# A change to a kernel

A Trainium2 kernel in Tile for eight cores. Each change is traced through the code before it is run; then its result is given, and at the end why.

## The inputs

From the reference program:

~~~python
D_MODEL = 1024
BATCH = 1
SEQ = 256
DEPTH = 2
N_EVEN = (DEPTH + 1) // 2
N_ODD = DEPTH // 2
D_FF = 2816
N_MOD = 9
EPS = 1e-6
ATT_HEADS = 4
ATT_QK_DIM = 64
ATT_V_DIM = 2 * ATT_QK_DIM
QK_COLS = ATT_HEADS * 2 * ATT_QK_DIM
ATT_WIDTH = ATT_HEADS * ATT_V_DIM
Q_BLOCK = 128
POOL_WINDOWS = (2, 4, 8, 16)
POOL_GROUPS = len(POOL_WINDOWS)
POOL_WIDTH = D_MODEL // 2
POOL_GROUP_DIM = POOL_WIDTH // POOL_GROUPS
AB_IN_WIDTH = 2 * QK_COLS + ATT_WIDTH + POOL_WIDTH
MIX_WIDTH = ATT_WIDTH + POOL_WIDTH
CONV_WIDTH = D_MODEL
CONV_K = 3
kernel_name = "hybrid_diffattn_pool_shortconv_macaron_adaln"
_drawn_inputs = setup_float32
def setup_float32(seed: int = 0) -> dict:
    key = jax.random.key(0)
    ks = jax.random.split(key, 24)
    f32 = jnp.float32
    def nrm(k, shape, scale):
        return jax.random.normal(k, shape, f32) * scale
    D = D_MODEL
    return {
        "x": nrm(ks[0], (BATCH, SEQ, D), 1.0),
        "c": nrm(ks[1], (BATCH, D), 1.0),
        "norm_g": 1.0 + nrm(ks[2], (DEPTH, 3, D), 0.05),
        "w_ada": nrm(ks[3], (DEPTH, D, N_MOD * D), D ** -0.5),
        "b_ada": nrm(ks[4], (DEPTH, N_MOD * D), 0.02),
        "ffn_wg": nrm(ks[5], (DEPTH, 2, D, D_FF), D ** -0.5),
        "ffn_wu": nrm(ks[6], (DEPTH, 2, D, D_FF), D ** -0.5),
        "ffn_wd": nrm(ks[7], (DEPTH, 2, D_FF, D), D_FF ** -0.5),
        "w_in_ab": nrm(ks[8], (N_EVEN, D, AB_IN_WIDTH), D ** -0.5),
        "qk_norm_g": 1.0 + nrm(ks[9], (N_EVEN, 2, ATT_QK_DIM), 0.05),
        "lambda_q1": nrm(ks[10], (N_EVEN, ATT_QK_DIM), 0.1),
        "lambda_k1": nrm(ks[11], (N_EVEN, ATT_QK_DIM), 0.1),
        "lambda_q2": nrm(ks[12], (N_EVEN, ATT_QK_DIM), 0.1),
        "lambda_k2": nrm(ks[13], (N_EVEN, ATT_QK_DIM), 0.1),
        "subln_g": 1.0 + nrm(ks[14], (N_EVEN, ATT_V_DIM), 0.05),
        "pool_w": nrm(ks[15], (N_EVEN, POOL_GROUPS, POOL_GROUP_DIM, POOL_GROUP_DIM), POOL_GROUP_DIM ** -0.5),
        "pool_scale": 1.0 + nrm(ks[16], (N_EVEN, POOL_WIDTH), 0.1),
        "w_out_ab": nrm(ks[17], (N_EVEN, MIX_WIDTH, D), MIX_WIDTH ** -0.5),
        "w_in_c": nrm(ks[18], (N_ODD, D, 3 * CONV_WIDTH), D ** -0.5),
        "conv_w": nrm(ks[19], (N_ODD, CONV_K, CONV_WIDTH), CONV_K ** -0.5),
        "w_out_c": nrm(ks[20], (N_ODD, CONV_WIDTH, D), CONV_WIDTH ** -0.5),
    }
def setup_float32(seed=0):
    import zlib
    import numpy as np
    out = dict(_drawn_inputs(seed))
    spreads = {}
    factors = {'qk_norm_g': 4.14, 'lambda_q1': 8.0, 'lambda_q2': 3.016, 'subln_g': 2.844}
    for name, (base, spread) in spreads.items():
        noise = np.random.default_rng([zlib.crc32(name.encode()), seed]).standard_normal(out[name].shape)
        drawn = base * np.exp(spread * noise) if base else spread * noise
        out[name] = __import__('jax').numpy.asarray(drawn.astype(out[name].dtype))
    for name, factor in factors.items():
        out[name] = (out[name] * factor).astype(out[name].dtype)
    return out
def setup_inputs():
    return {k: jnp.asarray(v).astype(jnp.bfloat16) for k, v in setup_float32(0).items()}
~~~

## The kernel

This version passes the check below. Parts that the changes do not touch are left out, as marked.

~~~python
import math
import numpy as np
import ml_dtypes
import concourse.bass as bass
from concourse import mybir
BF = mybir.dt.bfloat16
F32 = mybir.dt.float32
ALU = mybir.AluOpType
AF = mybir.ActivationFunctionType
AX = mybir.AxisListType
GROUPS = [list(range(8))]
ALL = ("core_a", "core_b", "hbm")
EPS = 1e-6
LAM_INIT = 0.8 - 0.6 * math.exp(-0.3 * 0)
NEG = -1e30
ENG = mybir.EngineType
C_MASK, C_MSA, C_MSB, C_MPB, C_BLK, C_STK, C_END = 0, 256, 320, 384, 448, 576, 640
def _const_tables():
    tab = np.zeros((8, 128, C_END), np.float32)
    p = np.arange(128)[:, None]
    for pid in range(8):
        h, j = pid // 2, pid % 2
# ... lines 23 to 48 left out
def kernel(tc, ins, outs):
    nc = tc.nc
    pid = nc.sync.partition_id()
# ... lines 52 to 54 left out
    tab_d = nc.inline_tensor(tab_np, name="core_tab")
    id_d = nc.inline_tensor(id_np, name="ident_tab")
    with tc.sbuf_pool(name="wt", bufs=1) as W, tc.sbuf_pool(name="sb", bufs=2) as S, \
# ... lines 58 to 60 left out
        V, A, T = nc.vector, nc.scalar, nc.tensor
        mm = T.matmul
        ld = nc.sync.dma_start
        sync_dep = mybir.DependencyInfo(mybir.DependencyClass.Sync, mybir.DependencyReason.DATA)
        wa = [W.tile([128, 9216], BF, name=f"wa{l}") for l in range(2)]
        wg = {(l, f): W.tile([128, 8, 352], BF, name=f"wg{l}{f}") for l in range(2) for f in range(2)}
        wu = {(l, f): W.tile([128, 8, 352], BF, name=f"wu{l}{f}") for l in range(2) for f in range(2)}
        wd = {(l, f): W.tile([128, 3, 1024], BF, name=f"wd{l}{f}") for l in range(2) for f in range(2)}
        wqk = W.tile([128, 8, 2, 128], BF, name="wqk")
        wvu = W.tile([128, 8, 2, 128], BF, name="wvu")
        wpool = W.tile([128, 128], BF, name="wpool")
        woab = W.tile([128, 8, 128], BF, name="woab")
        wc = W.tile([128, 8, 3, 128], BF, name="wc")
        woc = W.tile([128, 8, 128], BF, name="woc")
        pieces = []
        def piece(us, out, in_):
            pieces.append((us, out, in_))
        def p_up(key, w, src):
            for q in range(4):
                piece(0.54, w[key][:, 2 * q:2 * q + 2, :],
                      ins[src][key[0], key[1], q * 256:q * 256 + 256].rearrange("(t p) n -> p t n", p=128))
        def p_dn(l, f):
            for k in range(3):
                rows = 128 if k < 2 else 96
                piece(0.78, wd[l, f][0:rows, k, :], ins["ffn_wd"][l, f, k * 128:k * 128 + rows])
        def p_ada(l, i0, i1):
            for i in range(i0, i1):
                piece(0.78, wa[l][:, i * 1024:i * 1024 + 1024],
                      ins["w_ada"][l, bass.ds(pid * 128, 128), i * 1024:i * 1024 + 1024])
        wab = ins["w_in_ab"][0].rearrange("(t p) (c n) -> p t c n", p=128, c=4)
        wcv = ins["w_in_c"][0].rearrange("(t p) (c n) -> p t c n", p=128, c=3)
        p_up((0, 0), wu, "ffn_wu")
        p_dn(0, 0)
        p_ada(0, 2, 5)
        def p_sq(dst, src):
            for q in range(2):
                piece(0.73, dst[:, 4 * q:4 * q + 4], src[:, 4 * q:4 * q + 4])
        for ci in (1, 0, 2, 3):
            p_sq((wqk if ci < 2 else wvu)[:, :, ci % 2, :], wab[:, :, ci, bass.ds(h128, 128)])
        piece(0.2, wpool[:], ins["pool_w"][0, 0])
        p_ada(0, 5, 9)
# ... lines 102 to 110 left out
        for ci in (1, 2, 0):
            p_sq(wc[:, :, ci, :], wcv[:, :, ci, bass.ds(pid * 128, 128)])
        p_sq(woc[:], ins["w_out_c"][0].rearrange("(t p) n -> p t n", p=128))
        p_up((1, 1), wg, "ffn_wg")
        p_up((1, 1), wu, "ffn_wu")
        p_dn(1, 1)
        def feed(depth):
            ds = []
            for i, (t, out, in_) in enumerate(pieces):
                d = ld(out=out, in_=in_)
                k = 4 if i < 10 else depth
                if len(ds) >= k:
                    tc.add_manual_dep(d.ins, ds[-k].ins.name, sync_dep, reason="load pacing")
                ds.append(d)
        ad = A.dma_start
        pd = nc.gpsimd.dma_start
        c8 = W.tile([128, 8], BF, name="c8")
        ad(out=c8[:], in_=ins["c"].rearrange("o (p t) -> p (o t)", t=8))
        xr = W.tile([128, 2, 128], BF, name="xr")
        ad(out=xr[:], in_=ins["x"][0].rearrange("(b p) f -> p b f", p=128))
        idt = W.tile([128, 128], BF, name="idt")
        ad(out=idt[:], in_=id_d[:])
        gpid = nc.gpsimd.partition_id()
        pr1 = W.tile([32, 128], BF, name="pr1")
        pr2 = W.tile([32, 128], BF, name="pr2")
        V.memset(pr1[:], 0.0)
        V.memset(pr2[:], 0.0)
        pd(out=pr1[18:24, :], in_=ins["norm_g"].rearrange("l s p -> (l s) p"))
        pd(out=pr1[0:18, :], in_=ins["b_ada"].rearrange("l (i m p) -> (l i) (m p)", i=9, m=8)[:, bass.ds(gpid * 128, 128)])
        w0c = W.tile([128, 8, 2, 128], BF, name="w0c")
        w0v = ins["w_ada"][0].rearrange("(p t) (i m n) -> p t i (m n)", t=8, i=9, m=8)
        for i in range(2):
            ld(out=w0c[:, :, i, :], in_=w0v[:, :, i, bass.ds(pid * 128, 128)])
        for q in range(2):
            ld(out=wg[0, 0][:, 4 * q:4 * q + 4, :],
               in_=ins["ffn_wg"][0, 0, q * 512:q * 512 + 512].rearrange("(t p) n -> p t n", p=128))
        ccol = W.tile([128, 1], BF, name="ccol")
        tab = W.tile([128, C_END], BF, name="tab")
        pieces.insert(4, (0.05, ccol[:], ins["c"].rearrange("o p -> p o")[bass.ds(pid * 128, 128), :]))
        pieces.insert(11, (0.4, tab[:], tab_d[bass.ds(pid, 1), :, :].rearrange("o p f -> (o p) f")))
        pd(out=pr2[0:3, :], in_=ins["conv_w"][0])
        pd(out=pr2[3:4, :], in_=ins["pool_scale"][:, :])
        pd(out=pr2[4:5, :], in_=ins["subln_g"][:, :])
        for s in range(2):
            pd(out=pr2[5:7, s * 64:s * 64 + 64], in_=ins["qk_norm_g"][0])
        for i, n in enumerate(("lambda_q1", "lambda_k1", "lambda_q2", "lambda_k2")):
            pd(out=pr2[7 + i:8 + i, 0:64], in_=ins[n][:, :])
        feed(3)
        ident = idt[:]
        blk = tab[:, C_BLK:C_BLK + 128]
        wide = W.tile([128, 512], BF, name="wide")
        V.memset(wide[:], 1.0)
        ones = wide[:, 0:128]
        def warm(dst, n):
            d = dst.rearrange("p a b -> p (a b)") if len(dst.shape) == 3 else dst
            for _ in range(n):
                mm(d, ones, wide[:, 0:d.shape[1]], start=True, stop=True)
        negh = W.tile([128, 1], F32, name="negh")
        V.memset(negh[:], -0.5)
        epst = W.tile([128, 1], F32, name="epst")
        V.memset(epst[:], EPS)
        early = W.tile([128, 64], BF, name="early")
        V.tensor_copy(early[:], wide[:, bass.ds(j64, 64)])
        vbuf = W.tile([128, 258], BF, name="vbuf")
        V.memset(vbuf[:, 0:2], 0.0)
        coef = W.tile([128, 1], F32, name="coef")
        V.memset(coef[:], 1.0)
        class Exchange:
            def __init__(self, stream, dsts):
                self.cm = tc.collective(replica_groups=GROUPS, shared_outs=dsts, sems=len(dsts), stream=stream)
                self.cc, self.i = self.cm.__enter__(), 0
            def send(self, dst, src, kind, pattern):
                r = self.cc.sems[self.i]
                self.i += 1
                inc = self.cc.remote_dma_broadcast_einops(dst, src, remote_sem=r, **{kind: pattern})
                self.cc.wait_inc(r, inc, acquire=[dst])
                if self.i == len(self.cc.sems):
                    self.cm.__exit__(None, None, None)
        ex = [None]
        def allgather(dst, src):
            ex[0].send(dst, src, "repeat", "R p f -> S p R f")
        def alltoall(dst, src):
            ex[0].send(dst, src, "rearrange", "R p S f -> S p R f")
        def split(dst_hl, src):
            V.tensor_copy(dst_hl[0], src)
            V.tensor_tensor(dst_hl[1], src, dst_hl[0], ALU.subtract)
        spin = PU.tile([128, 512], F32, tag="u", name="spin")
        warm(spin[:], 8)
        cf = W.tile([128, 9], F32, name="cf")
        A.activation(cf[:, 0:8], c8[:], AF.Silu)
        chl = W.tile([128, 9, 2], BF, name="chl")
        split((chl[:, 0:8, 0], chl[:, 0:8, 1]), cf[:, 0:8])
        par = W.tile([128, 64], F32, name="par")
        identf = W.tile([128, 128], F32, name="identf")
        pt_ps = PM.tile([128, 32], BF, tag="m")
        x32 = W.tile([128, 2, 128], F32, name="x32")
        xps = [PM.tile([128, 128], BF, tag="m", name="xp") for hb in range(2)]
        for hb in range(2):
# ... lines 209 to 213 left out
        modv = [W.tile([128, 9], F32, name=f"modv{l}") for l in range(2)]
        avec, gvec, shv = {}, {}, {}
        def derive(l, i0, i1, tmp):
            def v0():
                V.tensor_tensor(modv[l][:, i0:i1], tmp, par[:, l * 9 + i0:l * 9 + i1], ALU.add)
            def v1():
                for s in range(3):
                    if i0 <= 3 * s + 2 < i1:
                        g = gvec[l, s] = W.tile([128, 1], F32, name=f"g{l}{s}")
                        V.tensor_scalar(g[:], modv[l][:, 3 * s + 2:3 * s + 3], 1.0 if s == 1 else 0.5, None, ALU.mult)
            def v15():
                for s in range(3):
                    if i0 <= 3 * s < i1:
                        v = shv[l, s] = W.tile([128, 2], BF, name=f"sh{l}{s}")
                        V.tensor_copy(v[:, 0:1], modv[l][:, 3 * s:3 * s + 1])
                for s in range(3):
                    if i0 <= 3 * s + 1 < i1:
                        a = avec[l, s] = W.tile([128, 1], F32, name=f"a{l}{s}")
                        V.scalar_tensor_tensor(a[:], modv[l][:, 3 * s + 1:3 * s + 2], 1.0,
                                               par[:, 18 + l * 3 + s:19 + l * 3 + s], ALU.add, ALU.mult)
                v2()
            def v2():
                for s in range(3):
                    if i0 <= 3 * s < i1:
                        v = shv[l, s]
                        V.tensor_tensor(v[:, 1:2], modv[l][:, 3 * s:3 * s + 1], v[:, 0:1], ALU.subtract)
            return [v0, v1, v15]
        def mods_mm(l, i0, i1):
            n = i1 - i0
            ps = PM.tile([128, 8, n, 2], F32, tag="m", name="mods")
            for i in range(n):
                for m in range(8):
                    col = (i0 + i) * 1024 + m * 128
                    mm(ps[:, m, i, :], wa[l][:, col:col + 128], chl[:, 8, :], start=True, stop=True)
            return ps
        def mods_pack(ps, dst, n):
            f = S.tile([128, 8, n], F32, tag=f"msum{n}", bufs=1, name="msum")
            V.tensor_reduce(f[:], ps[:], AX.X, ALU.add)
            V.tensor_copy(dst[:, :, 0:n], f[:])
            V.tensor_tensor(dst[:, :, n:2 * n], f[:], dst[:, :, 0:n], ALU.subtract)
        def mods_get(l, i0, i1, src):
            n = i1 - i0
            tmp = S.tile([128, n], F32, tag=f"mtmp{l}{i0}", bufs=1, name="mtmp")
            def v():
                V.tensor_reduce(tmp[:], src().rearrange("p s (z i) -> p i s z", z=2), AX.XY, ALU.add)
            return [v] + derive(l, i0, i1, tmp[:])
        ST = ("A", "B")
        class Half:
            pass
        nop = lambda: None
# ... lines 264 to 266 left out
        def open_ex(stream, what):
            dsts = []
            for w in what.split():
                if w[0] == "m":
                    dsts.append(mrcv[:])
                    continue
                h = hv["AB".index(w[1])]
                n = w[1]
                if w[0] == "r":
                    h.rn.append((S.tile([128, 8, 136], BF, tag="rcv" + n, name="rcv" + n), 128 + int(w[2:] or 0)))
                    dsts.append(h.rn[-1][0][:, :, 0:h.rn[-1][1]])
                elif w[0] == "y":
                    h.yq.append(S.tile([128, 8, 131], BF, tag="y" + n, name="y" + n))
                    dsts.append(h.yq[-1][:])
                else:
                    h.fin = S.tile([128, 8, 128], BF, tag="y" + n, name="fin" + n)
                    dsts.append(h.fin[:])
            ex[0] = Exchange(stream, dsts)
        def y_sq(hb):
            h = hv[hb]
            h.sq = S.tile([128, 128], BF, tag="sq", name="sq")
            A.activation(h.sq[:], x32[:, hb, :], AF.Square)
        def y_msg(hb, l, s):
            h = hv[hb]
            if h.msg is None:
                h.msg = S.tile([128, 131], BF, tag=f"ymsg{hb}", name="ymsg")
            V.tensor_scalar(h.msg[:, 0:128], x32[:, hb, :], avec[l, s][:], None, ALU.mult)
            V.tensor_copy(h.msg[:, 128:130], shv[l, s][:])
        def y_sum(hb):
            h = hv[hb]
            if h.msg is None:
                h.msg = S.tile([128, 131], BF, tag=f"ymsg{hb}", name="ymsg")
            sp = PM.tile([128, 1], F32, tag="m", name="sp")
            mm(sp[:], h.sq[:], ones[:, 0:1], start=True, stop=True)
            V.tensor_scalar(h.msg[:, 130:131], sp[:], 1.0 / 1024, EPS / 8, ALU.mult, ALU.add)
        def y_send(hb):
            h = hv[hb]
            h.yn = h.yq.pop(0)
            allgather(h.yn[:], h.msg[:])
            h.msg = None
        def norm(hb):
            h = hv[hb]
            h.y = h.yn
            ss = S.tile([128, 1], F32, tag="ss")
            V.tensor_reduce(ss[:], h.y[:, :, 130], AX.X, ALU.add)
            h.rc = S.tile([128, 1], F32, tag=f"rc{hb}")
            nc.gpsimd.tensor_tensor(h.rc[:], ss[:], negh[:], ALU.pow)
        def norm_bcast(hb):
            h = hv[hb]
            rp = PM.tile([128, 128], F32, tag="m")
            mm(rp[:], h.rc[:].broadcast_to([128, 128]), identf[:], start=True, stop=True)
            h.rb = S.tile([128, 128], F32, tag=f"rb{hb}")
            A.copy(h.rb[:], rp[:])
        def rb2(hb, rows, n):
            return hv[hb].rb[0:rows].rearrange("p (o f) -> p o f", o=1).broadcast_to([rows, n, 128])
        bias_t = {(l, f): W.tile([128, 3, 2], F32, name=f"bu{l}{f}") for l in range(2) for f in range(2)}
        def up_mm(l, f, hb, mt, gi, alone=False):
            h = hv[hb]
            n = 130 if hb == 0 else 128
            rows = 128 if mt < 2 else 96
            if gi == 0:
                h.ps[mt] = PU.tile([128, 2, 132], F32, tag="u", name="ups")
            elif alone:
                h.ps[mt] = PM.tile([128, 2, 132], F32, tag="m", name="ups")
            w = (wg, wu)[gi][l, f]
            for k in range(8):
                mm(h.ps[mt][0:rows, 0 if alone else gi, 0:n], w[:, k, mt * 128:mt * 128 + rows], h.y[:, k, 0:n],
                   start=k == 0, stop=k == 7)
        def up_t(l, f, hb, mt, gi=None):
            h = hv[hb]
            rows = 128 if mt < 2 else 96
            b = bias_t[l, f]
            if gi != 1:
                h.t[mt] = S.tile([128, 2, 128], BF, tag="t", bufs=3, name="t")
                h.sg[mt] = S.tile([128, 128], BF, tag="sg", bufs=3, name="sg")
            t, ps = h.t[mt], h.ps[mt]
            def silu():
                A.activation(h.sg[mt][0:rows], t[0:rows, 0, :], AF.Silu, bias=b[0:rows, mt, 0:1])
            if gi is None:
                if hb == 0:
                    V.tensor_reduce(b[0:rows, mt, :], ps[0:rows, :, 128:130], AX.X, ALU.add)
                V.tensor_tensor(t[0:rows], ps[0:rows, :, 0:128], rb2(hb, rows, 2), ALU.mult)
                silu()
            else:
                if hb == 0:
                    V.tensor_reduce(b[0:rows, mt, gi:gi + 1], ps[0:rows, 0, 128:130], AX.X, ALU.add)
                V.tensor_tensor(t[0:rows, gi, :], ps[0:rows, 0, 0:128], h.rb[0:rows], ALU.mult)
                if gi == 0:
                    silu()
        def up_act(l, f, hb, mt):
            h = hv[hb]
            rows = 128 if mt < 2 else 96
            V.scalar_tensor_tensor(h.act[0:rows, mt, :], h.t[mt][0:rows, 1, :], bias_t[l, f][0:rows, mt, 1:2],
                                   h.sg[mt][0:rows], ALU.add, ALU.mult)
        def down(l, f, hb, mods=None, ysum=lambda: None, ysend=lambda: None, nxt=None):
            h = hv[hb]
            w = wd[l, f]
            n = 2 * (mods[2] - mods[1]) if mods else 0
            snd = S.tile([128, 8, 136], BF, tag=f"snd{hb}")
            dn = [PD.tile([128, 4, 128], F32, tag=f"d{q}", name=f"d{q}") for q in range(2)]
            for ks in ((0, 1), (2,)):
                for m in range(8):
                    for k in ks:
                        rows = 128 if k < 2 else 96
                        mm(dn[m // 4][:, m % 4, :], w[0:rows, k, m * 128:m * 128 + 128], h.act[0:rows, k, :],
                           start=k == 0 and m % 4 == 0, stop=k == 2, skip_group_check=True)
                    if k == 1 and m == 3:
                        ysum()
                        ysend()
                if k == 1:
                    if mods:
                        mp = mods_mm(*mods)
                    up_t(l, f, hb, 2, 1)
                    up_act(l, f, hb, 2)
                    if mods:
                        mods_pack(mp, snd[:, :, 128:128 + n], n // 2)
            if nxt is not None:
                norm(nxt)
            A.copy(snd[:, 0:4, 0:128], dn[0][:])
            V.tensor_copy(snd[:, 4:8, 0:128], dn[1][:])
            h.rcv, w_ = h.rn.pop(0)
            assert w_ == 128 + n
            alltoall(h.rcv[:, :, 0:128 + n], snd[:, :, 0:128 + n])
        def update(l, s, hb, ps):
            V.scalar_tensor_tensor(x32[:, hb, :], ps, gvec[l, s][:], x32[:, hb, :], ALU.mult, ALU.add)
        def reduce(hb):
            h = hv[hb]
            h.ups = PM.tile([128, 512], F32, tag="m", name="rd")
            for r in range(8):
                mm(h.ups[:, 0:128], ident, h.rcv[:, r, 0:128], start=r == 0, stop=r == 7)
        def ffn_half(l, f, hb, red, upd, ym, ysum, ysend, opn, g_first=False, mods=None, get=(), hooks=(), nxt=None):
            h = hv[hb]
            h.ps, h.t, h.sg = [None] * 3, [None] * 3, [None] * 3
            h.act = S.tile([128, 3, 128], BF, tag=f"act{hb}")
            hooks, get = list(hooks) + [nop] * 3, list(get) + [nop] * 5
            if g_first:
                norm(hb)
                for mt in range(3):
                    up_mm(l, f, hb, mt, 0)
                norm_bcast(hb)
                for mt in range(3):
                    if mt == 2:
                        up_t(l, f, hb, 2, 0)
                    up_mm(l, f, hb, mt, 1, mt == 2)
                    if mt < 2:
                        up_t(l, f, hb, mt)
                    if mt == 1:
                        up_act(l, f, hb, 0)
                up_act(l, f, hb, 1)
                down(l, f, hb, mods, nxt=nxt)
                return
            up_mm(l, f, hb, 0, 0)
            hooks[0]()
            up_mm(l, f, hb, 0, 1)
            hooks[1]()
            norm_bcast(hb)
            up_t(l, f, hb, 0)
            up_mm(l, f, hb, 1, 0)
            hooks[2]()
            up_mm(l, f, hb, 1, 1)
            get[0]()
            red()
            up_t(l, f, hb, 1)
            get[1]()
            up_act(l, f, hb, 0)
            get[2]()
            upd()
            up_act(l, f, hb, 1)
            get[3]()
            up_mm(l, f, hb, 2, 0)
            ym()
            up_t(l, f, hb, 2, 0)
            up_mm(l, f, hb, 2, 1, True)
            down(l, f, hb, mods, ysum, lambda: (ysend(), opn()), nxt)
        kt = W.tile([128, 2, 128], F32, name="kt")
        vt = W.tile([128, 2, 2, 128], BF, name="vt")
        bqk = W.tile([128, 2], F32, name="bqk")
        bv = W.tile([128, 1], F32, name="bv")
        lam1 = W.tile([128, 1], F32, name="lam1")
        lps = W.tile([128, 2], F32, name="lps")
        le = W.tile([128, 2], F32, name="le")
        gg = W.tile([128, 1], F32, name="gg")
        gs = W.tile([128, 1], F32, name="gs")
        def mix_params1():
            p2 = PM.tile([128, 32], BF, tag="m")
            T.transpose(p2[:], pr2[:], ident[0:32, 0:32])
            V.tensor_copy(par[:, 32:64], p2[:])
            pl = S.tile([128, 2], BF, tag="lam", bufs=1)
            lv = par[:, 39:43].rearrange("p (a b) -> p a b", b=2)
            V.tensor_tensor(pl[:], lv[:, :, 0], lv[:, :, 1], ALU.mult)
            V.tensor_tensor(gg[:], par[:, 37:38], par[:, 38:39], ALU.mult)
            V.tensor_scalar(gs[:], par[:, 36:37], 1.0 - LAM_INIT, None, ALU.mult)
            lp = PM.tile([128, 2], F32, tag="m")
            mm(lp[:], ones, pl[:], start=True, stop=True)
            V.tensor_copy(lps[:], lp[:])
        def mix_params2():
            A.preload_act_table_set("natural_log_exp_and_others")
            A.activation(le[:], lps[:], AF.Exp)
        def mix_params3():
            V.scalar_tensor_tensor(coef[64:128], le[64:128, 1:2], -LAM_INIT, le[64:128, 0:1], ALU.add, ALU.subtract)
            V.tensor_tensor(lam1[:], le[:, 1:2], le[:, 0:1], ALU.subtract)
            V.tensor_scalar(lam1[:], lam1[:], 1.0 - LAM_INIT, None, ALU.add)
        def rs_ln(ss_ps, n, cols, tag):
            lnv = S.tile([128, cols], F32, tag=f"ln{tag}", name="lnv")
            A.activation(lnv[:], ss_ps, AF.Ln, scale=1.0 / n, bias=epst[:])
            return lnv
        def rs_exp(lnv, cols, tag):
            r = S.tile([128, cols], F32, tag=f"rs{tag}", name="rsv")
            A.activation(r[:], lnv[:], AF.Exp, scale=-0.5)
            return r
        def ab_qk(hb, ci, k0=0, k1=8):
            h = hv[hb]
            n = 130 if hb == 0 else 128
            if ci == 1 and k0 == 0:
                h.qk = PU.tile([128, 2, 132], F32, tag="u", name="qk")
                if hb == 0:
                    warm(h.qk[:], 2)
            for k in range(k0, k1):
                mm(h.qk[:, ci, 0:n], wqk[:, k, ci, :], h.y[:, k, 0:n], start=k == 0, stop=k == 7)
        def ab_vu(hb):
            h = hv[hb]
            h.vu = PU.tile([128, 256], F32, tag="u", name="vu")
            for k in range(8):
                mm(h.vu[:], h.y[:, k, 0:128], wvu[:, k].rearrange("p c n -> p (c n)"), start=k == 0, stop=k == 7)
        def ab_bias_mm():
            h = hv[0]
            h.bps = PM.tile([128, 2], F32, tag="m", name="bps")
            for k in range(8):
                mm(h.bps[:], wvu[:, k, 0, :], h.y[:, k, 128:130], start=k == 0, stop=k == 7)
        def ab_bias():
            V.tensor_reduce(bv[:], hv[0].bps[:], AX.X, ALU.add)
            V.tensor_tensor(bv[:], bv[:], lam1[:], ALU.mult)
        def ab_t(hb):
            h = hv[hb]
            if hb == 0:
                V.tensor_reduce(bqk[:], h.qk[:, :, 128:130], AX.X, ALU.add)
            t = h.qt = S.tile([128, 2, 128], F32, tag="qkt", name="qkt")
            V.tensor_tensor(t[:], h.qk[:, :, 0:128], rb2(hb, 128, 2), ALU.mult)
            h.sqk = S.tile([128, 192], BF, tag="sqk", name="sqk")
            h.tq = S.tile([128, 64], F32, tag="tq", name="tq")
            A.activation(h.sqk[:, 64:192], t[:, 1, :], AF.Square, bias=bqk[:, 1:2])
            V.tensor_scalar(h.tq[:], t[:, 0, bass.ds(j64, 64)], bqk[:, 0:1], None, ALU.add)
            A.activation(h.sqk[:, 0:64], h.tq[:], AF.Square)
        def ab_rs(hb, n):
            h = hv[hb]
            sp = fill("m", 192, n, "spq")
            mm(sp, blk, h.sqk[:], start=True, stop=True)
            h.rq = rs_exp(rs_ln(sp, 64, 192, "qk"), 192, "qk")
        def ab_qkn(hb):
            h = hv[hb]
            h.qh = S.tile([128, 64], F32, tag="qh", name="qh")
            V.scalar_tensor_tensor(kt[:, hb, :], h.qt[:, 1, :], bqk[:, 1:2], h.rq[:, 64:192], ALU.add, ALU.mult)
            V.scalar_tensor_tensor(h.qh[:], h.tq[:], gg[:], h.rq[:, 0:64], ALU.mult, ALU.mult)
        def ab_v(hb):
            h = hv[hb]
            V.tensor_scalar(vt[:, hb].rearrange("p c n -> p (c n)"), h.vu[:], h.rc[:], None, ALU.mult)
        def ab_sc(hb, n=0):
            h = hv[hb]
            nk = (hb + 1) * 128
            h.sc = fill("m", nk, n, "sc")
            ktf = kt[:].rearrange("p b n -> p (b n)")
            for s in range(2):
                rr = slice(64 * s, 64 * s + 64)
                mm(h.sc[rr, :], h.qh[rr, :], ktf[rr, 0:nk], start=True, stop=True)
        def ab_sm(hb):
            h = hv[hb]
            nk = (hb + 1) * 128
            sm = S.tile([128, nk], F32, tag=f"sm{hb}", name="sm")
            nmx = S.tile([128, 1], F32, tag="nmx", name="nmx")
            V.tensor_tensor_reduce(sm[:], h.sc, tab[:, C_MASK + 256 - nk:C_MASK + 256], -0.125, 3e38,
                                   ALU.add, ALU.min, nmx[:])
            h.pe = S.tile([128, nk], F32, tag=f"pe{hb}", name="pe")
            h.den = S.tile([128, 1], F32, tag=f"den{hb}", name="den")
            A.activation(h.pe[:], sm[:], AF.Exp, bias=nmx[:], scale=-1.0, accum_out=h.den[:])
        def ab_cm(hb):
            h = hv[hb]
            rd = S.tile([128, 1], F32, tag="rd", name="rden")
            V.reciprocal(rd[:], h.den[:])
            h.cm = S.tile([128, 64], F32, tag="cm", name="cm")
            V.tensor_scalar(h.cm[:], tab[:, C_STK:C_STK + 64], rd[:], coef[:], ALU.mult, ALU.mult)
        def ab_pool1(hb, n=0):
            h = hv[hb]
            h.omsg = S.tile([128, 128], BF, tag=f"omsg{hb}", name="omsg")
            h.dp = fill("m", 64, n, "dp")
            if hb == 0:
                mm(h.dp, vt[:, 0, 1, :], tab[:, C_MSA:C_MSA + 64], start=True, stop=True)
            else:
                mm(h.dp, vt[:, 0, 1, :], tab[:, C_MPB:C_MPB + 64], start=True, stop=False)
                mm(h.dp, vt[:, 1, 1, :], tab[:, C_MSB:C_MSB + 64], start=False, stop=True)
        def ab_pool2(hb):
            h = hv[hb]
            h.ds = S.tile([128, 64], BF, tag="ds", name="ds")
            V.tensor_copy(h.ds[:], h.dp)
        def ab_pool3(hb):
            h = hv[hb]
            h.pp = PM.tile([128, 64], F32, tag="m", name="pp")
            mm(h.pp[:], wpool[:], h.ds[:], start=True, stop=True)
        def ab_pool4(hb):
            h = hv[hb]
            V.tensor_scalar(h.omsg[:, 64:128], h.pp[:], par[:, 35:36], None, ALU.mult)
        def ab_wp(hb, n):
            h = hv[hb]
            wp = fill("m", 128, n, "wp").rearrange("p (a b) -> p a b", b=64)
            for b in range(hb + 1):
                mm(wp[:, b, :], h.pe[:, b * 128:b * 128 + 128], h.cm[:], start=True, stop=True)
            h.wt = S.tile([128, 2, 64], BF, tag="wt", name="wt")
            V.tensor_copy(h.wt[:, 0:hb + 1, :], wp[:, 0:hb + 1, :])
        def ab_op(hb):
            h = hv[hb]
            op = PM.tile([128, 64], F32, tag="m", name="op")
            for b in range(hb + 1):
                mm(op[:], vt[:, b, 0, :], h.wt[:, b, :], start=b == 0, stop=b == hb)
            h.so = S.tile([128, 64], BF, tag="so", name="so")
            A.activation(h.so[:], op[:], AF.Square, bias=bv[:])
            h.og = S.tile([128, 64], F32, tag="og", name="og")
            V.tensor_scalar(h.og[:], op[:], bv[:], gs[:], ALU.add, ALU.mult)
        def ab_sp2(hb):
            h = hv[hb]
            sp2 = PM.tile([128, 64], F32, tag="m", name="sp2")
            mm(sp2[:], ones, h.so[:], start=True, stop=True)
            h.lno = rs_ln(sp2[:], 128, 64, "o")
        def ab_omsg(hb):
            h = hv[hb]
            ro = rs_exp(h.lno, 64, "o")
            V.tensor_tensor(h.omsg[:, 0:64], h.og[:], ro[:], ALU.mult)
            h.rcv = h.rn.pop(0)[0]
            allgather(h.rcv[:, :, 0:128], h.omsg[:])
        def ab_out2(hb):
            h = hv[hb]
            h.ups = PM.tile([128, 512], F32, tag="m", name="rd")
            for k in range(8):
                part, hd = k // 4, k % 4
                mm(h.ups[:, 0:128], woab[:, k, :], h.rcv[:, 2 * hd:2 * hd + 2, part * 64:part * 64 + 64],
                   start=k == 0, stop=k == 7)
        bc = W.tile([128, 3], F32, name="bc")
        dcw = W.tile([128, 3, 128], BF, name="dcw")
        def c_params():
            for jj in range(3):
                V.tensor_scalar(dcw[:, jj, :], ident, par[:, 32 + jj:33 + jj], None, ALU.mult)
        def c_proj(hb):
            h = hv[hb]
            n = 130 if hb == 0 else 128
            h.cps = []
            for gi, grp in enumerate(((1, 2), (0,))):
                ps = PU.tile([128, 2, 132], F32, tag="u", name="cps")
                if gi == 0:
                    warm(ps[:], 2)
                h.cps.append(ps)
                for q, ci in enumerate(grp):
                    for k in range(8):
                        mm(ps[:, q, 0:n], wc[:, k, ci, :], h.y[:, k, 0:n], start=k == 0, stop=k == 7)
                if gi == 0:
                    norm_bcast(hb)
        def c_t(hb, gi):
            h = hv[hb]
            ps, g0, ng = ((h.cps[0], 1, 2), (h.cps[1], 0, 1))[gi]
            if gi == 0:
                h.ct = S.tile([128, 3, 128], F32, tag="ct", name="ct")
# ... lines 625 to 627 left out
            if gi == 0:
                h.xi = S.tile([128, 128], F32, tag="cxi", name="cxi")
                A.activation(h.xi[:], h.ct[:, 2, :], AF.Identity, bias=bc[:, 2:3])
        def c_v(hb):
            h = hv[hb]
            o = 2 + hb * 128
            V.scalar_tensor_tensor(vbuf[:, o:o + 128], h.ct[:, 1, :], bc[:, 1:2], h.xi[:], ALU.add, ALU.mult)
        def c_conv(hb):
            h = hv[hb]
            h.cv = PM.tile([128, 128], F32, tag="m", name="cv")
            o = hb * 128
            for jj in range(3):
                mm(h.cv[:], dcw[:, jj, :], vbuf[:, o + jj:o + jj + 128], start=jj == 0, stop=jj == 2)
        def c_omsg(hb):
            h = hv[hb]
            h.omsg = S.tile([128, 128], BF, tag=f"omsg{hb}", name="omsg")
            V.scalar_tensor_tensor(h.omsg[:], h.ct[:, 0, :], bc[:, 0:1], h.cv[:], ALU.add, ALU.mult)
            h.rcv = h.rn.pop(0)[0]
            allgather(h.rcv[:, :, 0:128], h.omsg[:])
        def c_out(hb):
            h = hv[hb]
            h.ups = PM.tile([128, 512], F32, tag="m", name="rd")
            for k in range(8):
                mm(h.ups[:, 0:128], woc[:, k, :], h.rcv[:, k, 0:128], start=k == 0, stop=k == 7)
        dgl = W.tile([128, 128], BF, name="dgl")
        def final(hb, n):
            h = hv[hb]
            ps = fill("m", 128, n, "fps")
            mm(ps, x32[:, hb, :], identf[:], start=True, stop=False)
            for r in range(8):
                mm(ps, h.rcv[:, r, 0:128], dgl[:], start=False, stop=r == 7)
            msg = S.tile([128, 128], BF, tag=f"omsg{hb}")
            V.tensor_copy(msg[:], ps)
            allgather(h.fin[:], msg[:])
            ld(out=outs[0][0, hb * 128:hb * 128 + 128, :], in_=h.fin[:].rearrange("p r f -> p (r f)"))
        class steps:
            def __init__(self, l, s, hb, mm_=reduce):
                nl, ns = (l, s + 1) if s < 2 else (l + 1, 0)
                self.red = lambda: mm_(hb)
                def upd():
                    update(l, s, hb, hv[hb].ups[:, 0:128])
                    y_sq(hb)
                self.upd = upd
                self.ym = lambda: y_msg(hb, nl, ns)
                self.ysum = lambda: y_sum(hb)
                self.ysend = lambda: y_send(hb)
            def all(self):
                return self.red, self.upd, self.ym, self.ysum, self.ysend
        def rget(l, i0, i1, hb):
            h = hv[hb]
            return mods_get(l, i0, i1, lambda: h.rcv[:, :, 128:128 + 2 * (i1 - i0)])
        mrcv = S.tile([128, 8, 8], BF, tag="mrcv", bufs=1)
        msnd = S.tile([128, 8, 8], BF, tag="msnd", bufs=1)
        def OE(stream, what):
            return lambda: open_ex(stream, what)
        def fill(tag, cols, n, name):
            t = PM.tile([128, 512], F32, tag=tag, name=name)
            warm(t[:], n)
            return t[:, 0:cols]
        open_ex("P", "yA yB")
        m0 = PU.tile([128, 2, 2], F32, tag="u")
        for hb in range(2):
            y_sq(hb)
        for hb in range(2):
            y_sum(hb)
        for i in range(2):
            for t in range(8):
                mm(m0[:, i, :], w0c[:, t, i, :], chl[:, t, :], start=t == 0, stop=t == 7)
            if i == 0:
                warm(spin[:], 2)
        ms0 = S.tile([128, 2], F32, tag="ms0", bufs=1)
        V.tensor_reduce(ms0[:], m0[:], AX.X, ALU.add)
        for v in derive(0, 0, 2, ms0[:]):
            v()
        for hb in range(2):
            y_msg(hb, 0, 0)
            y_send(hb)
        A.activation(cf[:, 8:9], ccol[:], AF.Silu)
        split((chl[:, 8:9, 0], chl[:, 8:9, 1]), cf[:, 8:9])
        mix_params1()
        warm(spin[:], 8)
        open_ex("Q", "rA6 yA")
        ffn_half(0, 0, 0, nop, nop, nop, nop, nop, nop, g_first=True, mods=(0, 2, 5), nxt=1)
        ffn_half(0, 0, 1, *steps(0, 0, 0).all(), OE("P", "rB yB m rA yA"), get=rget(0, 2, 5, 0), nxt=0)
        mix_params2()
        ab_qk(0, 1)
        ab_qk(0, 0)
# ... lines 715 to 718 left out
        mix_params3()
        ab_rs(0, 2)
        ab_bias()
        ab_v(0)
        sB = steps(0, 0, 1)
        sB.red()
        sB.upd()
        sB.ym()
        ab_qkn(0)
        ab_pool1(0)
        ab_sc(0, 2)
        sB.ysum()
        sB.ysend()
        mp = mods_mm(0, 5, 9)
        ab_pool2(0)
        ab_sm(0)
# ... lines 735 to 737 left out
        norm(1)
        mods_pack(mp, msnd[:], 4)
        alltoall(mrcv[:], msnd[:])
        ab_wp(0, 2)
        ab_qk(1, 1)
        ab_op(0)
        ab_qk(1, 0, 0, 4)
        ab_sp2(0)
        ab_qk(1, 0, 4, 8)
        norm_bcast(1)
        ab_omsg(0)
        ab_vu(1)
        ab_t(1)
        ab_rs(1, 1)
        for v in mods_get(0, 5, 9, lambda: mrcv[:]):
            v()
        ab_qkn(1)
        ab_v(1)
        sA = steps(0, 1, 0, ab_out2)
        ab_pool1(1, 3)
        sA.red()
# ... lines 759 to 768 left out
        ab_cm(1)
        ab_wp(1, 3)
        norm(0)
        def h0():
            ab_op(1)
        def h1():
            ab_sp2(1)
            ab_omsg(1)
            A.preload_act_table_set("silu_and_others")
        ffn_half(0, 1, 0, *steps(0, 1, 1, ab_out2).all(), OE("P", "rA6 yA"), mods=(1, 0, 3), hooks=(h0, h1), nxt=1)
        ffn_half(0, 1, 1, *steps(0, 2, 0).all(), OE("Q", "rB yB"), get=rget(1, 0, 3, 0), nxt=0)
        ffn_half(1, 0, 0, *steps(0, 2, 1).all(), OE("P", "rA4 yA"), mods=(1, 3, 5), nxt=1)
        ffn_half(1, 0, 1, *steps(1, 0, 0).all(), OE("Q", "rB8 yB rA yA"), mods=(1, 5, 9), get=rget(1, 3, 5, 0), nxt=0)
        c_params()
        c_proj(0)
        sB = steps(1, 0, 1)
        gB = rget(1, 5, 9, 1)
        c_t(0, 0)
        sB.red()
        sB.upd()
        c_t(0, 1)
# ... lines 790 to 808 left out
        sA.ysum()
        sA.ysend()
        open_ex("P", "rB yB")
        c_omsg(1)
        norm(0)
        ffn_half(1, 1, 0, *steps(1, 1, 1, c_out).all(), OE("Q", "rA fA rB fB"), nxt=1)
        ffn_half(1, 1, 1, lambda: final(0, 0), nop, nop, nop, nop, nop)
        final(1, 5)
~~~

## The check

Each version is built for the chip and then run in the instruction-level simulator with its race detector on. The run must end, and the outputs must be finite and agree with the reference within bounds. A version can fail by a data race, a semaphore race, a deadlock, NaN or inf, wrong values, a read of memory that it has not written, or a refusal by the build. The simulator fills memory that was never written with NaN and refuses most reads of bytes that still belong to an earlier tile. Tile gives a tile its slot at its first write; tiles of one tag take their slots in the order in which the code first writes them, while other ready work may be reordered; a deadlock over slots is found when the kernel is built.

## Change 1, to the kernel above

~~~diff
--- before.py
+++ after.py
@@ -114,29 +114,29 @@
         p_up((1, 1), wg, "ffn_wg")
         p_up((1, 1), wu, "ffn_wu")
         p_dn(1, 1)
-        def feed(depth):
-            ds = []
-            for i, (t, out, in_) in enumerate(pieces):
+        bank = [0.0]
+        def feed(us, ev=None):
+            bank[0] += us
+            while pieces and bank[0] > 0.3:
+                t, out, in_ = pieces.pop(0)
                 d = ld(out=out, in_=in_)
-                k = 4 if i < 10 else depth
-                if len(ds) >= k:
-                    tc.add_manual_dep(d.ins, ds[-k].ins.name, sync_dep, reason="load pacing")
-                ds.append(d)
+                if ev is not None:
+                    tc.add_manual_dep(d.ins, ev.ins.name, sync_dep, reason="load pacing")
+                bank[0] -= t
         ad = A.dma_start
-        pd = nc.gpsimd.dma_start
         c8 = W.tile([128, 8], BF, name="c8")
         ad(out=c8[:], in_=ins["c"].rearrange("o (p t) -> p (o t)", t=8))
         xr = W.tile([128, 2, 128], BF, name="xr")
         ad(out=xr[:], in_=ins["x"][0].rearrange("(b p) f -> p b f", p=128))
         idt = W.tile([128, 128], BF, name="idt")
         ad(out=idt[:], in_=id_d[:])
-        gpid = nc.gpsimd.partition_id()
         pr1 = W.tile([32, 128], BF, name="pr1")
         pr2 = W.tile([32, 128], BF, name="pr2")
         V.memset(pr1[:], 0.0)
         V.memset(pr2[:], 0.0)
-        pd(out=pr1[18:24, :], in_=ins["norm_g"].rearrange("l s p -> (l s) p"))
-        pd(out=pr1[0:18, :], in_=ins["b_ada"].rearrange("l (i m p) -> (l i) (m p)", i=9, m=8)[:, bass.ds(gpid * 128, 128)])
+        bada = W.tile([18, 1024], BF, name="bada")
+        ad(out=bada[:], in_=ins["b_ada"].rearrange("l (i n) -> (l i) n", i=9))
+        ad(out=pr1[18:24, :], in_=ins["norm_g"].rearrange("l s p -> (l s) p"))
         w0c = W.tile([128, 8, 2, 128], BF, name="w0c")
         w0v = ins["w_ada"][0].rearrange("(p t) (i m n) -> p t i (m n)", t=8, i=9, m=8)
         for i in range(2):
@@ -146,16 +146,16 @@
                in_=ins["ffn_wg"][0, 0, q * 512:q * 512 + 512].rearrange("(t p) n -> p t n", p=128))
         ccol = W.tile([128, 1], BF, name="ccol")
         tab = W.tile([128, C_END], BF, name="tab")
-        pieces.insert(4, (0.05, ccol[:], ins["c"].rearrange("o p -> p o")[bass.ds(pid * 128, 128), :]))
+        pieces.insert(7, (0.05, ccol[:], ins["c"].rearrange("o p -> p o")[bass.ds(pid * 128, 128), :]))
         pieces.insert(11, (0.4, tab[:], tab_d[bass.ds(pid, 1), :, :].rearrange("o p f -> (o p) f")))
-        pd(out=pr2[0:3, :], in_=ins["conv_w"][0])
-        pd(out=pr2[3:4, :], in_=ins["pool_scale"][:, :])
-        pd(out=pr2[4:5, :], in_=ins["subln_g"][:, :])
-        for s in range(2):
-            pd(out=pr2[5:7, s * 64:s * 64 + 64], in_=ins["qk_norm_g"][0])
-        for i, n in enumerate(("lambda_q1", "lambda_k1", "lambda_q2", "lambda_k2")):
-            pd(out=pr2[7 + i:8 + i, 0:64], in_=ins[n][:, :])
-        feed(3)
+        def load_pr2():
+            ad(out=pr2[0:3, :], in_=ins["conv_w"][0])
+            ad(out=pr2[3:4, :], in_=ins["pool_scale"][:, :])
+            ad(out=pr2[4:5, :], in_=ins["subln_g"][:, :])
+            for s in range(2):
+                ad(out=pr2[5:7, s * 64:s * 64 + 64], in_=ins["qk_norm_g"][0])
+            for i, n in enumerate(("lambda_q1", "lambda_k1", "lambda_q2", "lambda_k2")):
+                ad(out=pr2[7 + i:8 + i, 0:64], in_=ins[n][:, :])
         ident = idt[:]
         blk = tab[:, C_BLK:C_BLK + 128]
         wide = W.tile([128, 512], BF, name="wide")
@@ -171,6 +171,8 @@
         V.memset(epst[:], EPS)
         early = W.tile([128, 64], BF, name="early")
         V.tensor_copy(early[:], wide[:, bass.ds(j64, 64)])
+        p128 = nc.vector.partition_id() * 128
+        V.tensor_copy(pr1[0:18, :], bada[:, bass.ds(p128, 128)])
         vbuf = W.tile([128, 258], BF, name="vbuf")
         V.memset(vbuf[:, 0:2], 0.0)
         coef = W.tile([128, 1], F32, name="coef")
@@ -298,12 +300,13 @@
                 h.msg = S.tile([128, 131], BF, tag=f"ymsg{hb}", name="ymsg")
             sp = PM.tile([128, 1], F32, tag="m", name="sp")
             mm(sp[:], h.sq[:], ones[:, 0:1], start=True, stop=True)
-            V.tensor_scalar(h.msg[:, 130:131], sp[:], 1.0 / 1024, EPS / 8, ALU.mult, ALU.add)
-        def y_send(hb):
+            h.ssev = V.tensor_scalar(h.msg[:, 130:131], sp[:], 1.0 / 1024, EPS / 8, ALU.mult, ALU.add)
+        def y_send(hb, us=1.5):
             h = hv[hb]
             h.yn = h.yq.pop(0)
             allgather(h.yn[:], h.msg[:])
             h.msg = None
+            feed(us, h.ssev)
         def norm(hb):
             h = hv[hb]
             h.y = h.yn
@@ -383,10 +386,11 @@
             if nxt is not None:
                 norm(nxt)
             A.copy(snd[:, 0:4, 0:128], dn[0][:])
-            V.tensor_copy(snd[:, 4:8, 0:128], dn[1][:])
+            ev = A.copy(snd[:, 4:8, 0:128], dn[1][:])
             h.rcv, w_ = h.rn.pop(0)
             assert w_ == 128 + n
             alltoall(h.rcv[:, :, 0:128 + n], snd[:, :, 0:128 + n])
+            feed(2.3, ev)
         def update(l, s, hb, ps):
             V.scalar_tensor_tensor(x32[:, hb, :], ps, gvec[l, s][:], x32[:, hb, :], ALU.mult, ALU.add)
         def reduce(hb):
@@ -398,7 +402,7 @@
             h = hv[hb]
             h.ps, h.t, h.sg = [None] * 3, [None] * 3, [None] * 3
             h.act = S.tile([128, 3, 128], BF, tag=f"act{hb}")
-            hooks, get = list(hooks) + [nop] * 3, list(get) + [nop] * 5
+            hooks, get = list(hooks) + [nop] * 4, list(get) + [nop] * 5
             if g_first:
                 norm(hb)
                 for mt in range(3):
@@ -420,6 +424,7 @@
             up_mm(l, f, hb, 0, 1)
             hooks[1]()
             norm_bcast(hb)
+            hooks[3]()
             up_t(l, f, hb, 0)
             up_mm(l, f, hb, 1, 0)
             hooks[2]()
@@ -432,10 +437,10 @@
             get[2]()
             upd()
             up_act(l, f, hb, 1)
+            up_mm(l, f, hb, 2, 0)
+            up_t(l, f, hb, 2, 0)
             get[3]()
-            up_mm(l, f, hb, 2, 0)
             ym()
-            up_t(l, f, hb, 2, 0)
             up_mm(l, f, hb, 2, 1, True)
             down(l, f, hb, mods, ysum, lambda: (ysend(), opn()), nxt)
         kt = W.tile([128, 2, 128], F32, name="kt")
@@ -585,12 +590,13 @@
             sp2 = PM.tile([128, 64], F32, tag="m", name="sp2")
             mm(sp2[:], ones, h.so[:], start=True, stop=True)
             h.lno = rs_ln(sp2[:], 128, 64, "o")
-        def ab_omsg(hb):
+        def ab_omsg(hb, us):
             h = hv[hb]
             ro = rs_exp(h.lno, 64, "o")
-            V.tensor_tensor(h.omsg[:, 0:64], h.og[:], ro[:], ALU.mult)
+            ev = V.tensor_tensor(h.omsg[:, 0:64], h.og[:], ro[:], ALU.mult)
             h.rcv = h.rn.pop(0)[0]
             allgather(h.rcv[:, :, 0:128], h.omsg[:])
+            feed(us, ev)
         def ab_out2(hb):
             h = hv[hb]
             h.ups = PM.tile([128, 512], F32, tag="m", name="rd")
@@ -641,9 +647,10 @@
         def c_omsg(hb):
             h = hv[hb]
             h.omsg = S.tile([128, 128], BF, tag=f"omsg{hb}", name="omsg")
-            V.scalar_tensor_tensor(h.omsg[:], h.ct[:, 0, :], bc[:, 0:1], h.cv[:], ALU.add, ALU.mult)
+            ev = V.scalar_tensor_tensor(h.omsg[:], h.ct[:, 0, :], bc[:, 0:1], h.cv[:], ALU.add, ALU.mult)
             h.rcv = h.rn.pop(0)[0]
             allgather(h.rcv[:, :, 0:128], h.omsg[:])
+            feed(2.5, ev)
         def c_out(hb):
             h = hv[hb]
             h.ups = PM.tile([128, 512], F32, tag="m", name="rd")
@@ -688,6 +695,7 @@
         m0 = PU.tile([128, 2, 2], F32, tag="u")
         for hb in range(2):
             y_sq(hb)
+        load_pr2()
         for hb in range(2):
             y_sum(hb)
         for i in range(2):
@@ -699,15 +707,17 @@
         V.tensor_reduce(ms0[:], m0[:], AX.X, ALU.add)
         for v in derive(0, 0, 2, ms0[:]):
             v()
+        ev0 = V.tensor_copy(chl[:, 8:9, 0], cf[:, 0:1])
+        feed(2.2, ev0)
         for hb in range(2):
             y_msg(hb, 0, 0)
-            y_send(hb)
+            y_send(hb, 2.2)
         A.activation(cf[:, 8:9], ccol[:], AF.Silu)
         split((chl[:, 8:9, 0], chl[:, 8:9, 1]), cf[:, 8:9])
-        mix_params1()
-        warm(spin[:], 8)
+        warm(spin[:], 5)
         open_ex("Q", "rA6 yA")
         ffn_half(0, 0, 0, nop, nop, nop, nop, nop, nop, g_first=True, mods=(0, 2, 5), nxt=1)
+        mix_params1()
         ffn_half(0, 0, 1, *steps(0, 0, 0).all(), OE("P", "rB yB m rA yA"), get=rget(0, 2, 5, 0), nxt=0)
         mix_params2()
         ab_qk(0, 1)
@@ -728,7 +738,7 @@
         ab_pool1(0)
         ab_sc(0, 2)
         sB.ysum()
-        sB.ysend()
+        y_send(1, 3.0)
         mp = mods_mm(0, 5, 9)
         ab_pool2(0)
         ab_sm(0)
@@ -738,17 +748,17 @@
         norm(1)
         mods_pack(mp, msnd[:], 4)
         alltoall(mrcv[:], msnd[:])
-        ab_wp(0, 2)
+        ab_wp(0, 4)
         ab_qk(1, 1)
         ab_op(0)
         ab_qk(1, 0, 0, 4)
         ab_sp2(0)
         ab_qk(1, 0, 4, 8)
         norm_bcast(1)
-        ab_omsg(0)
+        ab_omsg(0, 3.0)
         ab_vu(1)
         ab_t(1)
-        ab_rs(1, 1)
+        ab_rs(1, 2)
         for v in mods_get(0, 5, 9, lambda: mrcv[:]):
             v()
         ab_qkn(1)
@@ -773,9 +783,10 @@
             ab_op(1)
         def h1():
             ab_sp2(1)
-            ab_omsg(1)
+            ab_omsg(1, 2.3)
+        def h3():
             A.preload_act_table_set("silu_and_others")
-        ffn_half(0, 1, 0, *steps(0, 1, 1, ab_out2).all(), OE("P", "rA6 yA"), mods=(1, 0, 3), hooks=(h0, h1), nxt=1)
+        ffn_half(0, 1, 0, *steps(0, 1, 1, ab_out2).all(), OE("P", "rA6 yA"), mods=(1, 0, 3), hooks=(h0, h1, nop, h3), nxt=1)
         ffn_half(0, 1, 1, *steps(0, 2, 0).all(), OE("Q", "rB yB"), get=rget(1, 0, 3, 0), nxt=0)
         ffn_half(1, 0, 0, *steps(0, 2, 1).all(), OE("P", "rA4 yA"), mods=(1, 3, 5), nxt=1)
         ffn_half(1, 0, 1, *steps(1, 0, 0).all(), OE("Q", "rB8 yB rA yA"), mods=(1, 5, 9), get=rget(1, 3, 5, 0), nxt=0)
@@ -814,3 +825,4 @@
         ffn_half(1, 1, 0, *steps(1, 1, 1, c_out).all(), OE("Q", "rA fA rB fB"), nxt=1)
         ffn_half(1, 1, 1, lambda: final(0, 0), nop, nop, nop, nop, nop)
         final(1, 5)
+        assert not pieces
~~~

### Trace

1. Hunks in order.
 - `feed` becomes a credit account: `bank[0] += us`, then pieces are popped while `bank[0] > 0.3`, each optionally tied to `ev`.
 - The `pd` DMAs and `gpid` go. `bada` [18,1024] BF, its load and the `norm_g` load are issued from ScalarE.
 - `ccol` is inserted at 7 instead of 4; `tab` stays at 11.
 - The `pr2` loads move into `load_pr2()`, and `feed(3)` goes.
 - A VectorE copy `pr1[0:18] <- bada[:, ds(p128,128)]` is new.
 - `y_sum` keeps `h.ssev`; `y_send` feeds 1.5 by default.
 - In `down` the second PSUM copy moves to ScalarE and is followed by `feed(2.3, ev)`.
 - `ffn_half` gains `hooks[3]`, and mt 2 is reordered against `get[3]` and `ym`.
 - `ab_omsg(hb, us)` and `c_omsg` feed.
 - The main body adds `ev0` with `feed(2.2, ev0)`, moves `mix_params1`, changes warm counts, uses `y_send(1, 3.0)`, and ends with `assert not pieces`.

2. Small operands. `bada` has rows l*9+i and columns m*128+p. `bass.ds(p128, 128)` takes the core's m, giving [18,128], the same bytes as the old DMA. Start partition is 0 on both sides and both are in SBUF. `pr1[18:24]` comes from a DMA, so partition 18 is not an engine start. Both follow `V.memset(pr1[:], 0.0)` in code, and Tile orders the writes. `p128` is set one line before use. This closes.

3. `ev0` writes `chl[:, 8:9, 0]` from `cf[:, 0:1]`, which the Silu wrote. The later `split((chl[:, 8:9, 0], ...))` overwrites it before `mods_mm` reads `chl[:, 8, :]`. This closes at that `split`.

4. The `down` copy: `A.copy(snd[:, 4:8, 0:128], dn[1][:])` is a ScalarE PSUM read into SBUF, which the Trainium skill's PSUM page allows. `dn[0]` and `dn[1]` are read by one engine in turn. Legal.

5. `load_pr2()` follows `y_sq` and precedes `mix_params1`, which now stands after the first `ffn_half`. `mix_params1` writes `par[:, 32:64]`, and its `lps` is read in `mix_params2` later. `load_pr2` writes rows 0-10; the rest were memset. Closed.

6. The larger matter: formerly every weight load stood in code before every reader. Now a load exists only once `feed` has popped it. Is each piece popped before its first reader in code order? Queue with costs: `wu00` 4x0.54, `wd00` 3x0.78, `ccol` 0.05 (index 7), `wa[0]` i=2,3,4 at 0.78, `tab` 0.4 (index 11), wqk ci=1 2x0.73, ci=0 2x0.73, wvu ci=2 2x0.73, ci=3 2x0.73, `wpool` 0.2, then `wa[0]` i=5,6,7,8 at 0.78. The left-out lines 102-110 append after that; they are not needed here.

7. First trips.
 - `feed(2.2, ev0)`: 2.2 -> 1.66 -> 1.12 -> 0.58 -> 0.04; all four `wu00`.
 - `y_send(0, 2.2)`: 2.24 -> 1.46 -> 0.68 -> -0.10; three `wd00`.
 - `y_send(1, 2.2)`: 2.10 -> 2.05 (`ccol`) -> 1.27 -> 0.49 -> -0.29; i=2,3,4.
 The `ccol` Silu stands after that loop, and `mods=(0, 2, 5)` needs exactly those columns. In time.

8. First `ffn_half(0, 0, 0, ..., g_first=True)`: `ysum` and `ysend` are the defaults, so only `feed(2.3, ev)` runs: 2.01 -> 1.61 (`tab`) -> 0.88 -> 0.15; wqk ci=1 done. Second `ffn_half(0, 0, 1, ...)`: `y_send(0)` gives 1.65 -> 0.92 -> 0.19, wqk ci=0 done. Then `feed(2.3)`: 2.49 -> 1.76 -> 1.03 -> 0.30, with one half of ci=3 still queued.

9. Is the test `0.30 > 0.3` true? `ab_vu(0)` must precede `ab_v(0)`, since only `ab_vu` sets `h.vu`, and no exchange message, hence no `feed`, fits before `yB`. In units of 2^-53: 2.2 is 19815838360430184, 0.78 is 7025615418697974, 2.3 is 20716558285904280, 0.73 is 6575255455960924. Rounding occurs at 2.10 (tie, up to ...956088), at 2.05 (up to ...219040), at 2.01 (tie, up to ...029400) and at 1.61 (tie, up to ...133004). The rest is exact: 0.15 is 1351079888211156, 0.19 is 1711367858400796, 2.49 is 22427926144305076. After three pieces 2702159776422304 remains, against 2702159776422297.5 for the literal 0.3. The test is true by 6.5 units, so the last ci=3 half is popped and the bank is -0.43. `wvu` is complete for `ab_vu(0)`.

10. Next credit: `sB.ysum()`, then `y_send(1, 3.0)`. Bank 2.57 -> 2.37 (`wpool`) -> 1.59 (i=5) -> 0.81 (i=6) -> 0.03 (i=7). 0.03 is not above 0.3, so the loop ends. Piece i=8, the only writer of `wa[0][:, 8192:9216]`, stays in the list. No rounding is near this limit.

11. The very next line is `mp = mods_mm(0, 5, 9)`. Its i runs 0..3; at i=3, `col = 8 * 1024 + m * 128`, so its eight matmuls read `wa[0][:, 8192:9216]` as stationary operand. The piece is popped only by `ab_omsg(0, 3.0)`, well below. Can Tile bring that load forward? It tracks dependencies in code order: the later load is a write after the matmul's read, so it waits for the matmul instead. Nothing else writes those columns. They are read never written, on every schedule and every core.

12. Remaining places. From bank 0.03, `ab_omsg(0, 3.0)` pops i=8, too late. Later layers' pieces lie partly in left-out lines, so their margins and `assert not pieces` are not totalled; lines 759-768 and 790-808 may hold further sends. `hooks[3]` with `h3` matches the four-argument list. In `ffn_half`, `up_t(l, f, hb, 2, 0)` right after its own `up_mm` has its `h.ps[2]` and `h.rb` written. `get[3]` still precedes `ym`, so `avec` exists before `y_msg`. Nothing further found there.

13. Weighing: the read of `wa[0][:, 8192:9216]` in `mods_mm(0, 5, 9)` is certain and met early, before any later weight could run short. Any NaN downstream follows from that read. The forecast is failure by a read of never-written memory, with NaN as the nearest other label, and a firing of `assert not pieces` as a possibility the printed lines do not settle.

Verdict before the run: it reads memory that it has not written, or goes out of bounds (chance of passing: 4 in 100).

### Result

The version read memory that it had not written, or went out of bounds.

~~~text
concourse.bass_interp.WorkerFailure: Worker process crashed during simulation: 2 (exit code 1), 4 (exit code 1), 5 (exit code 1), 6 (exit code 1), 7 (exit code 1), 8 (exit code 1)
Worker 2 raised RuntimeError: Attempt to read data for sbuf tensor wa0_115 (id: 6) accessed memory that's uninitialized
(The other workers' errors are in this exception's `raised`, and on stderr.)
~~~

## Trying a fix

Steps 10 and 11 found it: wa0 in worker 2's message is wa[0], whose columns 8192:9216 mods_mm(0, 5, 9) reads before i=8 is popped. Credit must precede every first reader. The up_mm and c_proj readers likely run short too, so three printed grants rise.

~~~diff
--- before.py
+++ after.py
@@ -302,5 +302,5 @@
             mm(sp[:], h.sq[:], ones[:, 0:1], start=True, stop=True)
             h.ssev = V.tensor_scalar(h.msg[:, 130:131], sp[:], 1.0 / 1024, EPS / 8, ALU.mult, ALU.add)
-        def y_send(hb, us=1.5):
+        def y_send(hb, us=2.5):
             h = hv[hb]
             h.yn = h.yq.pop(0)
@@ -391,5 +391,5 @@
             assert w_ == 128 + n
             alltoall(h.rcv[:, :, 0:128 + n], snd[:, :, 0:128 + n])
-            feed(2.3, ev)
+            feed(3.0, ev)
         def update(l, s, hb, ps):
             V.scalar_tensor_tensor(x32[:, hb, :], ps, gvec[l, s][:], x32[:, hb, :], ALU.mult, ALU.add)
@@ -739,5 +739,5 @@
         ab_sc(0, 2)
         sB.ysum()
-        y_send(1, 3.0)
+        y_send(1, 6.0)
         mp = mods_mm(0, 5, 9)
         ab_pool2(0)
~~~

Before mods_mm(0, 5, 9) the credit grows by 5.4: two down calls, one default y_send and the explicit grant. That covers i=8 at 0.78 and leaves several units ahead for later weights; the final assert gains too. Larger grants only pop pieces earlier, into tiles of their own, with no new slot or space. The order and costs in lines 102-110 and the hidden sends remain the main risk, beside a fault that the first one hid. Chance of passing: 77 in 100.

The patched version passed the check.

The pass confirms that the added credit covers the printed reader and that `assert not pieces` holds for the patched version, which was not run on a chip. The patch cures the fault, but by amounts: no construct ties a reader to its piece. It gives up part of the pacing, since loads are released at earlier events. Raising the defaults of `y_send` and `down` rests on a guess at left-out lines, and no hunk was tested alone.

## Why change 1 failed

Tile orders accesses as the code writes them, so a load that `feed` has not yet popped comes after its reader and cannot serve it. The earlier kernel was protected by `feed(3)`, which issued every piece before any of these readers.

A chip would be harmed: by the code the load follows the matmul, which would use whatever SBUF held; not run.

The trace in hindsight. Steps 10 and 11 decided it, and both hold.

Step 9 recounts correctly, but the finding does not hang on it: a false test would give 3.30 after the next grant, then 2.57, and the same 0.03. The result agrees with the test being true, since it does not name `wvu`. Lines 715-718 are left out, but `rB yB m rA yA` lets no message stand between `rB`, sent in `down`, and `yB`.

Step 12 left later margins and `assert not pieces` open. The failing run does not settle the later margins for that version. The patched version passes with larger grants in later calls too, so its pass does not show whether the original later grants would have sufficed.

To carry over. When loads issued up front become loads popped by a running credit, run the credit in code order and check, for each reader, that the last piece it touches is popped before it; a load written after its reader in Tile cannot serve it.
